# A change to a kernel

A Trainium2 kernel in Tile. Each change is traced through the code before it is run; then its result is given, and at the end why.

## The inputs

From the reference program:

~~~python
D_MODEL = 2048
BATCH = 1
SEQ = 512
DEPTH = 1
GRID_W = 64
R_HEADS = 16
R_HEAD_DIM = 64
R_WIDTH = R_HEADS * R_HEAD_DIM
DECAY_LORA = 64
ICLR_LORA = 64
A_Q_HEADS = 16
A_KV_HEADS = 4
A_HEAD_DIM = 64
A_GROUP = A_Q_HEADS // A_KV_HEADS
A_WIDTH = A_Q_HEADS * A_HEAD_DIM
A_KV_WIDTH = A_KV_HEADS * A_HEAD_DIM
AXIS_DIM = A_HEAD_DIM // 2
Q_BLOCK = 128
ROPE_THETA = 10000.0
N_BRANCHES = 2
NORM_EPS = 1e-6
GN_EPS = 64e-5
SHIFT_SIZES = (R_WIDTH, R_WIDTH, R_WIDTH, 2 * DECAY_LORA, 2 * ICLR_LORA)
SHIFT_WIDTH = 3 * R_WIDTH + 2 * DECAY_LORA + 2 * ICLR_LORA
REST_SIZES = (R_WIDTH, A_WIDTH, A_KV_WIDTH, A_KV_WIDTH, A_WIDTH, N_BRANCHES * D_MODEL)
D_IN = SHIFT_WIDTH + 2 * R_WIDTH // 2 * 1 + 2 * A_WIDTH + 2 * A_KV_WIDTH + N_BRANCHES * D_MODEL - R_WIDTH + R_WIDTH // 1 * 0
kernel_name = "hybrid_rwkv7_axial_gqa_gated_block"
_first_inputs = setup_inputs
_narrow_inputs = setup_inputs
~~~

The reference program's inputs, by name, type and shape:

~~~text
x: float32 [1, 512, 2048]
norm_g: float32 [1, 2048]
w_in: float32 [1, 2048, 11008]
shift_mu: float32 [1, 2, 3328]
w0: float32 [1, 2, 1024]
w_up: float32 [1, 2, 64, 1024]
a0: float32 [1, 2, 1024]
a_up: float32 [1, 2, 64, 1024]
k_k: float32 [1, 1024]
k_a: float32 [1, 1024]
r_k: float32 [1, 1024]
gn_w: float32 [1, 1024]
gn_b: float32 [1, 1024]
q_norm_g: float32 [1, 64]
k_norm_g: float32 [1, 64]
w_branch_rwkv: float32 [1, 1024, 2048]
w_branch_attn: float32 [1, 1024, 2048]
w_out: float32 [1, 2048, 2048]
final_norm_g: float32 [2048]
~~~

## The kernel

This version passes the check below.

~~~python
from contextlib import ExitStack, nullcontext
import numpy as np
import concourse.bass as bass
import concourse.tile as tile
from concourse import mybir
F32 = mybir.dt.float32
F32R = mybir.dt.float32r
AF = mybir.ActivationFunctionType
ALU = mybir.AluOpType
AX = mybir.AxisListType
PSUM = bass.MemoryType.PSUM
DRAM = bass.MemoryType.DRAM
T = 512
D = 2048
NKT = 16
C = 64
NC = T // C
NT = 8
NSTRIP = 86
HS = float(np.exp(-0.5))
NORM_EPS = 1e-6
GN_EPS = 64e-5
S_R, S_K, S_V, S_WD, S_AD, S_Z, S_Q, S_KA, S_VA, S_ZA, S_GR, S_GA = 0, 8, 16, 24, 25, 26, 34, 42, 44, 46, 54, 70
P_NG, P_MU0, P_MU1, P_W0, P_A0, P_KK, P_KA, P_RK, P_GW, P_GB, P_QG, P_KG = 0, 16, 42, 68, 84, 100, 108, 116, 124, 132, 140, 141
NPAR = 142
def constants():
    ident = np.eye(128, dtype=np.float32)
    s = np.arange(128)[:, None] % C
    t = np.arange(C)[None, :]
    mk = np.zeros((128, 2, 2, 2, C), np.float32)
    for d in range(2):
        strict = (t > s) if d == 0 else (t < s)
        incl = (t >= s) if d == 0 else (t <= s)
        mk[:, d, 0, 0], mk[:, d, 0, 1] = strict, incl
        mk[:, d, 1, 0], mk[:, d, 1, 1] = incl, strict
    reset = np.ones((128, T), np.float32)
    reset[:, ::C] = 0.0
    half = np.arange(128)[:, None] // C
    hs = (half == np.arange(2)[None, :]).astype(np.float32)
    blk = (half == np.arange(128)[None, :] // C).astype(np.float32)
    j = np.arange(32)[None, :]
    low = (np.arange(128)[:, None] % 32 > j).astype(np.float32)
    one = (np.arange(128)[:, None] % 32 == j).astype(np.float32)
    small = np.concatenate([ident, mk.reshape(128, 512), reset, hs, blk, low, one], axis=1)
    f32 = np.float32
    rows = T // 64
    row = np.repeat(np.arange(rows, dtype=f32), 64)
    col = np.tile(np.arange(64, dtype=f32), rows)
    freqs = (f32(10000.0) ** (-np.arange(0, 32, 2, dtype=f32) / f32(32))).astype(f32)
    ang = np.concatenate([row[:, None] * freqs, col[:, None] * freqs], axis=-1).astype(f32)
    cos, sin = np.cos(ang).astype(f32).T, np.sin(ang).astype(f32).T
    ch = (np.arange(128) % 64) // 2
    sign = np.where(np.arange(128) % 2 == 0, -1.0, 1.0).astype(f32)[:, None]
    rope = np.concatenate([cos[ch], sin[ch] * sign], axis=1)
    return np.ascontiguousarray(small), np.ascontiguousarray(rope)
K_ID, K_MK, K_RST, K_HS, K_BLK, K_LOW, K_ONE = 0, 128, 640, 1152, 1154, 1282, 1314
NCON = 1346
def layout(inputs):
    a = {n: np.asarray(v) for n, v in inputs.items()}
    cols = lambda v: v.reshape(-1, 128).T
    rep = lambda v: np.concatenate([v, v]).reshape(128, 1)
    mu = a["shift_mu"][0]
    par = np.concatenate([
        cols(a["norm_g"][0]), cols(mu[0]), cols(mu[1]),
        cols(a["w0"][0]), cols(a["a0"][0]),
        cols(a["k_k"][0]), cols(a["k_a"][0]), cols(a["r_k"][0]),
        cols(a["gn_w"][0]), cols(a["gn_b"][0]),
        rep(a["q_norm_g"][0]), rep(a["k_norm_g"][0])], axis=1)
    up = np.concatenate([a["w_up"][0], a["a_up"][0]])
    up = np.concatenate([up, up], axis=1)
    up = up.reshape(4, 128, NT, 128).transpose(2, 1, 0, 3)
    strips = lambda w, n: w.reshape(w.shape[0] // 128, 128, n, 128).transpose(2, 1, 0, 3)
    con, rope = constants()
    out = dict(
        x=a["x"][0], par=par, up=up,
        w_in=strips(a["w_in"][0], NSTRIP),
        wbr=strips(a["w_branch_rwkv"][0], 16),
        wba=strips(a["w_branch_attn"][0], 16),
        wo=a["w_out"][0].reshape(16, 128, 4, 512).transpose(2, 1, 0, 3),
        fg=np.broadcast_to(a["final_norm_g"][None], (128, D)),
        con=con, rope=rope)
    return {n: np.ascontiguousarray(v) for n, v in out.items()}
class Weave:
    UNIT = 217
    def __init__(self, dense):
        self.t = 0
        self.dense = dense
        self.tasks = []
        self.flags = {}
        self.seq = 0
    def flag(self, name, lag=0):
        self.flags[name] = self.t + lag
    def has(self, name):
        return name in self.flags and self.flags[name] <= self.t
    def add(self, prio, gen):
        self.tasks.append([prio, self.seq, self.t, None, gen])
        self.seq += 1
    def run(self, keep=False):
        while self.tasks or (not keep and not self.dense.empty()):
            ready = [k for k in self.tasks if k[2] <= self.t and (k[3] is None or self.has(k[3]))]
            if ready:
                k = min(ready)
                try:
                    cost, wait, need = next(k[4])
                    self.t += cost
                    k[2], k[3] = self.t + wait, need
                except StopIteration:
                    self.tasks.remove(k)
            elif self.dense.step(self):
                self.t += self.UNIT
            else:
                times = [k[2] for k in self.tasks if k[3] is None or k[3] in self.flags]
                times += [self.flags[k[3]] for k in self.tasks if k[3] in self.flags]
                times = [v for v in times if v > self.t]
                assert times, "stuck"
                self.t = min(times)
class Dense:
    AHEAD = 3
    def __init__(self, load, mult):
        self.load, self.mult = load, mult
        self.strips = []
        self.queue = []
        self.pending = None
    def add(self, spec, need=None):
        self.strips.append((need, spec))
    def empty(self):
        return not (self.strips or self.queue or self.pending)
    def _feed(self, weave):
        while len(self.queue) < self.AHEAD:
            if self.pending is None:
                for j, (need, spec) in enumerate(self.strips):
                    if need is None or weave.has(need):
                        del self.strips[j]
                        self.pending = [spec, 0]
                        if "pre" in spec:
                            spec["pre"]()
                        break
                else:
                    return
            spec, q = self.pending
            self.queue.append([spec, q, self.load(spec, q), 0])
            self.pending = [spec, q + 1] if q + 1 < spec["nq"] else None
    def step(self, weave):
        self._feed(weave)
        if not self.queue:
            return False
        part = self.queue[0]
        spec, q, w, j = part
        self.mult(spec, q, w, j)
        part[3] += 1
        if part[3] == 12:
            self.queue.pop(0)
            if q + 1 == spec["nq"]:
                spec["done"](spec["acc"])
                if "flag" in spec:
                    weave.flag(spec["flag"], 3000)
        return True
OPT = dict(manual=True, tls=True, sub="dve", subwait=50000, fwait=6000, gn=15000, u1=2000, u2=1000, c1=700, c2=700, c3=1150, fly=5, scale='pool', prb=4)
def context(nc):
    return tile.TileContext(nc, schedule_with_timeline_sim=OPT["tls"])
def emit(nc, tc, A, out, dbg=None):
    with (tc.manual_schedule(engines={mybir.EngineType.PE}) if OPT["manual"] else nullcontext()):
        emit_all(nc, tc, A, out, dbg)
def emit_all(nc, tc, A, out, dbg):
    ve, ac, po, pe, sp = nc.vector, nc.scalar, nc.gpsimd, nc.tensor, nc.sync
    def f(ap):
        return ap.bitcast(F32)
    def tap(name, ap):
        if dbg is not None and name in dbg:
            sp.dma_start(out=dbg[name], in_=ap)
    top = ExitStack()
    cp = top.enter_context(tc.tile_pool(name="cp", bufs=1))
    big = top.enter_context(tc.tile_pool(name="big", bufs=1))
    wp = top.enter_context(tc.tile_pool(name="wp", bufs=2))
    ps = top.enter_context(tc.tile_pool(name="ps", bufs=2, space=PSUM))
    dr = top.enter_context(tc.tile_pool(name="dr", bufs=1, space=DRAM))
    con = cp.tile([128, NCON], F32, name="con")
    par = cp.tile([128, NPAR], F32, name="par")
    ident = con[:, K_ID:K_ID + 128]
    mk = con[:, K_MK:K_MK + 512].rearrange("p (d e t) -> p d e t", d=2, e=2)
    rst = con[:, K_RST:K_RST + T]
    hs2 = con[:, K_HS:K_HS + 2]
    blk = cp.tile([128, 128], F32R, name="blk")
    der = cp.tile([128, 66], F32, name="der")
    mhalf = cp.tile([128, 16], F32, name="mhalf")
    c0 = der[:, 0:26]
    oka = der[:, 26:34]
    wah = der[:, 34:66]
    pc = lambda i: par[:, i:i + 1]
    ch = lambda ap: ap.rearrange("p (c t) -> p c t", t=C)
    lo_, hi_ = slice(0, 64), slice(64, 128)
    def rsqrt(dst, src, n):
        po.tensor_tensor(out=dst, in0=src, in1=mhalf[:, :n], op=ALU.pow)
    def split(dst_hi, dst_lo, src, eng=None):
        ac.copy(dst_hi, src)
        (eng or ve).tensor_tensor(out=dst_lo, in0=src, in1=f(dst_hi), op=ALU.subtract)
    fsp = dr.tile([NSTRIP - S_Z, 128, T], F32, name="fsp")
    osp = dr.tile([NT, 128, T], F32, name="osp")
    tsp = dr.tile([NT, 128, 4, T], F32, name="tsp")
    hh = big.tile([128, NKT, T], F32R, name="hh", tag="hi")
    hl = big.tile([128, NKT, T], F32R, name="hl", tag="lo")
    def load(spec, q):
        raw = wp.tile([128, 4, 128], F32, tag="raw", name="raw", bufs=4)
        sp.dma_start(out=raw, in_=spec["src"][:, q * 4:(q + 1) * 4, :])
        wh = wp.tile([128, 4, 128], F32R, tag="wh", name="wh", bufs=3)
        wl = wp.tile([128, 4, 128], F32R, tag="wl", name="wl", bufs=3)
        split(wh, wl, raw)
        return wh, wl
    def mult(spec, q, w, jj):
        j, u = jj // 3, jj % 3
        kt = q * 4 + j
        if kt == 0 and u == 0:
            spec["acc"] = ps.tile([128, T], F32, tag="acc", name="acc", bufs=2)
        acc, (xh, xl) = spec["acc"], spec["x"]
        last = kt == spec["nq"] * 4 - 1
        pe.matmul(acc, lhsT=w[1 if u == 2 else 0][:, j, :], rhs=(xl if u == 1 else xh)[:, kt, :],
                  start=(kt == 0 and u == 0), stop=(last and u == 2))
    dense = Dense(load, mult)
    W = Weave(dense)
    def strip(s, done, need=None, flag=None):
        spec = dict(src=A["w_in"][s], nq=4, x=(hh, hl), done=done)
        if flag:
            spec["flag"] = flag
        dense.add(spec, need)
    def shifted(acc, s, dst):
        ac.activation(dst, acc, AF.Copy, scale=c0[:, s:s + 1])
        ve.scalar_tensor_tensor(out=dst[:, 1:T], in0=acc[:, 0:T - 1], scalar=pc(P_MU0 + s), in1=dst[:, 1:T], op0=ALU.mult, op1=ALU.add)
        ve.scalar_tensor_tensor(out=dst[:, 0:T - 1], in0=acc[:, 1:T], scalar=pc(P_MU1 + s), in1=dst[:, 0:T - 1], op0=ALU.mult, op1=ALU.add)
    with tc.tile_pool(name="xp", bufs=1) as xp, tc.tile_pool(name="xps", bufs=3, space=PSUM) as xps:
        xt = []
        for tt in range(4):
            t_ = xp.tile([128, D], F32, name=f"x{tt}")
            sp.dma_start(out=t_, in_=A["x"][tt * 128:(tt + 1) * 128, :])
            xt.append(t_)
            if tt == 0:
                ac.dma_start(out=con, in_=A["con"])
                ac.dma_start(out=par, in_=A["par"])
        po.memset(mhalf, -0.5)
        ac.copy(blk, con[:, K_BLK:K_BLK + 128])
        ve.tensor_tensor(out=c0, in0=par[:, P_MU0:P_MU0 + 26], in1=par[:, P_MU1:P_MU1 + 26], op=ALU.add)
        ve.tensor_scalar(out=c0, in0=c0, scalar1=-1.0, scalar2=1.0, op0=ALU.mult, op1=ALU.add)
        ve.tensor_scalar(out=oka, in0=par[:, P_KA:P_KA + 8], scalar1=-1.0, scalar2=1.0, op0=ALU.mult, op1=ALU.add)
        ve.tensor_scalar(out=wah, in0=par[:, P_W0:P_W0 + 32], scalar1=0.5, scalar2=None, op0=ALU.mult)
        for tt in range(4):
            sq = xp.tile([128, D], F32, name="xsq", tag="xsq", bufs=1)
            ss = xp.tile([128, 2], F32, name=f"ss{tt}")
            ac.activation(sq, xt[tt], AF.Square, accum_out=ss[:, 0:1])
            ve.tensor_scalar(out=ss[:, 0:1], in0=ss[:, 0:1], scalar1=1.0 / D, scalar2=NORM_EPS, op0=ALU.mult, op1=ALU.add)
            rsqrt(ss[:, 1:2], ss[:, 0:1], 1)
            ve.tensor_scalar(out=xt[tt], in0=xt[tt], scalar1=ss[:, 1:2], scalar2=None, op0=ALU.mult)
        for kt in range(NKT):
            pt = xps.tile([128, T], F32, name="xT", tag="xT")
            for tt in range(4):
                pe.transpose(pt[:, tt * 128:(tt + 1) * 128], xt[tt][:, kt * 128:(kt + 1) * 128], ident)
            ac.activation(hh[:, kt, :], pt, AF.Copy, scale=pc(P_NG + kt))
            ve.scalar_tensor_tensor(out=hl[:, kt, :], in0=pt, scalar=pc(P_NG + kt), in1=f(hh[:, kt, :]), op0=ALU.mult, op1=ALU.subtract)
    ra = ExitStack()
    rw = ra.enter_context(tc.tile_pool(name="rw", bufs=1))
    pr_ = ra.enter_context(tc.tile_pool(name="psr", bufs=3, space=PSUM))
    def g_tile(nm):
        return pr_.tile([128, T], F32, tag="g", name=nm, bufs=3)
    def c_tile(nm):
        return pr_.tile([128, T], F32, tag="c", name=nm, bufs=3)
    AL = rw.tile([128, 2, NC, 2, 128], F32, name="AL")
    L2 = rw.tile([128, 2, NC, 2, 128], F32, name="L2")
    XP = rw.tile([128, 2, NC, 128], F32, name="XP")
    LQ = rw.tile([128, NC, 128], F32, name="LQ")
    po.memset(L2, 0.0)
    po.memset(XP, 0.0)
    po.memset(LQ, 0.0)
    L2b = L2.rearrange("p d c e (h t) -> p d c (e h) t", h=2)
    def temp(nm, dt=F32):
        return rw.tile([128, T], dt, name=nm, tag="e", bufs=4)
    st = rw.tile([128, 4, T], F32R, name="st", tag="lb")
    def lowrank_in(base, s):
        def done(acc):
            y = temp("lw")
            shifted(acc, s, y)
            if base == 0:
                ac.activation(y, y, AF.Tanh)
            for d in range(2):
                a0, b0 = (0, 64) if d == 0 else (64, 0)
                ac.copy(st[a0:a0 + 64, base + d], y[a0:a0 + 64])
                ve.tensor_tensor(out=st[b0:b0 + 64, base + d], in0=y[a0:a0 + 64], in1=f(st[a0:a0 + 64, base + d]), op=ALU.subtract)
        return done
    def lowrank():
        yield 0, 0, "ad"
        for i in range(NT):
            ur = rw.tile([128, 4, 128], F32, name="ur", tag="e", bufs=4)
            uh = rw.tile([128, 4, 128], F32R, name="uh", tag="e", bufs=4)
            ul = rw.tile([128, 4, 128], F32R, name="ul", tag="e", bufs=4)
            ac.dma_start(out=ur, in_=A["up"][i])
            split(uh, ul, ur)
            yield 0, 3000, None
            for j in range(4):
                pw = g_tile("pw")
                pe.matmul(pw, lhsT=uh[:, j, :], rhs=st[:, j], start=True, stop=False)
                pe.matmul(pw, lhsT=ul[:, j, :], rhs=st[:, j], start=False, stop=True)
                col = j * 8 + i
                la = temp("la0")
                ac.activation(la, pw, AF.Tanh, scale=0.5, bias=wah[:, col:col + 1])
                ac.dma_start(out=tsp[i, :, j], in_=la)
                yield 432, 600, None
            W.flag(f"low{i}", 3000)
        W.flag("low")
    rkv = {}
    def shift_strip(nm, i, s):
        def done(acc):
            dst = rw.tile([128, T], F32, name=nm, tag=nm)
            rkv[nm, i] = dst
            shifted(acc, s, dst)
        strip(s, done, need=None if i == 0 else f"B{i - 1}", flag=f"{nm}{i}")
    def filler(s):
        def done(acc):
            tg = wp.tile([128, T], F32, tag="tg", name="tg", bufs=2)
            if S_Q <= s < S_ZA:
                ac.copy(tg, acc)
            else:
                ac.activation(tg, acc, AF.Tanh, scale=0.5)
                if s < S_GR:
                    ve.scalar_tensor_tensor(out=tg, in0=tg, scalar=1.0, in1=acc, op0=ALU.add, op1=ALU.mult)
            ac.dma_start(out=fsp[s - S_Z], in_=tg)
        strip(s, done)
    fact = {}
    def stage_a(i):
        for nm in ("k", "r", "v"):
            yield 0, 0, f"{nm}{i}"
        yield 0, 0, f"low{i}"
        if i:
            yield 0, 0, f"B{i - 1}"
        k, r, v = rkv["k", i], rkv["r", i], rkv["v", i]
        la = rw.tile([128, 4, T], F32, name="la")
        sp.dma_start(out=la, in_=tsp[i])
        kk = rw.tile([128, T], F32, name="kk")
        sq = temp("sq")
        ac.activation(sq, k, AF.Square, scale=pc(P_KK + i))
        ac.activation(kk, k, AF.Copy, scale=pc(P_KK + i))
        yield 0, 1500, None
        pss = g_tile("pss")
        for tt in range(4):
            pe.matmul(pss[:, 2 * tt:2 * tt + 2], lhsT=sq[:, tt * 128:(tt + 1) * 128], rhs=hs2, start=True, stop=True)
        rs = rw.tile([128, 16], F32, name="rs")
        ve.tensor_scalar(out=rs[:, 0:8], in0=pss[:, 0:8], scalar1=1e-24, scalar2=None, op0=ALU.max)
        rsqrt(rs[:, 8:16], rs[:, 0:8], 8)
        rb = temp("rb").rearrange("p (t h c) -> p t h c", t=4, h=2)
        ve.tensor_copy(rb, rs[:, 8:16].rearrange("p (t h) -> p t h", h=2).unsqueeze(3).to_broadcast([128, 4, 2, C]))
        ve.tensor_scalar(out=la, in0=la, scalar1=0.5, scalar2=0.5, op0=ALU.mult, op1=ALU.add)
        yield 250, 4500, None
        prb = g_tile("prb")
        for tt in range(4):
            pe.transpose(prb[:, tt * 128:(tt + 1) * 128], rb[:, tt].rearrange("p h c -> p (h c)"), ident)
        ve.tensor_tensor(out=kk, in0=kk, in1=prb, op=ALU.mult)
        ks = rw.tile([128, T], F32, name="ks", bufs=2)
        dirs = []
        BK = rw.tile([128, 2, NC, 128], F32, name="BK", tag="bko")
        PC = rw.tile([128, 2, NC], F32, name="PC", bufs=2)
        for d in range(2):
            sg, a = la[:, d], la[:, 2 + d]
            cs = temp("cs0") if d == 0 else rw.tile([128, T], F32, name="cs1")
            ve.tensor_tensor_scan(cs, rst, sg, 0.0, ALU.mult, ALU.add)
            if d == 0:
                po.tensor_tensor(out=sg, in0=cs, in1=sg, op=ALU.subtract)
                ci, ce = cs, sg
            else:
                ve.tensor_tensor(out=ch(cs), in0=ch(cs)[:, :, C - 1:C].to_broadcast([128, NC, C]), in1=ch(cs), op=ALU.subtract)
                po.tensor_tensor(out=sg, in0=cs, in1=sg, op=ALU.add)
                ci, ce = sg, cs
            ke = ks if d == 0 else temp("ke1")
            ve.tensor_scalar(out=ke, in0=a, scalar1=pc(P_KA + i), scalar2=oka[:, i:i + 1], op0=ALU.mult, op1=ALU.add)
            po.tensor_tensor(out=ke, in0=ke, in1=k, op=ALU.mult)
            po.tensor_tensor(out=a, in0=a, in1=kk, op=ALU.mult)
            e2 = rw.tile([128, T], F32, name=f"e2{d}")
            ac.activation(e2, ci, AF.Exp, scale=-HS)
            ac.activation(ci, ci, AF.Exp, scale=HS)
            ac.activation(ce, ce, AF.Exp, scale=-HS)
            po.tensor_scalar(out=PC[:, d, :].unsqueeze(2), in0=ch(e2)[:, :, C - 1:C] if d == 0 else ch(e2)[:, :, 0:1],
                             scalar1=1.0, scalar2=0.0, op0=ALU.mult, op1=ALU.add)
            for src, s0 in ((a, 0), (ke, 1)):
                for h0 in (0, 64):
                    sl = s0 if h0 == 0 else 1 - s0
                    ve.tensor_tensor(out=BK[h0:h0 + 64, d, :, sl * C:(sl + 1) * C], in0=ch(src)[h0:h0 + 64], in1=ch(ci)[h0:h0 + 64], op=ALU.mult)
            dirs.append((ce, e2))
        po.tensor_tensor(out=ks, in0=ks, in1=ke, op=ALU.add)
        ve.scalar_tensor_tensor(out=ks, in0=r, scalar=pc(P_RK + i), in1=ks, op0=ALU.mult, op1=ALU.mult)
        fact[i] = (kk, ks, dirs, BK, PC)
        W.flag(f"A{i}", 6000)
        yield 428, 0, None
    def tile_task(i):
        yield 0, 0, f"A{i}"
        yield 0, 0, f"D{i - 1}" if i else "low"
        r, v = rkv["r", i], rkv["v", i]
        kk, ks, dirs, BK, PC = fact[i]
        for d in range(2):
            e1, e2 = dirs[d]
            for h0, eo, sl in ((0, 0, 0), (64, 1, 1)):
                ve.scalar_tensor_tensor(out=AL[h0:h0 + 64, d, :, eo, sl * C:(sl + 1) * C], in0=ch(kk)[h0:h0 + 64], scalar=-1.0,
                                        in1=ch(e1)[h0:h0 + 64], op0=ALU.mult, op1=ALU.mult)
            for h0, eo, sl in ((0, 0, 1), (64, 1, 0)):
                (po if d else ve).tensor_tensor(out=AL[h0:h0 + 64, d, :, eo, sl * C:(sl + 1) * C], in0=ch(r)[h0:h0 + 64], in1=ch(e2)[h0:h0 + 64], op=ALU.mult)
        yield 0, OPT['fwait'], None
        LB = rw.tile([128, 2, NC, C], F32, name="LB", tag="lb")
        for c in range(0, NC, 2):
            two = slice(c, c + 2)
            lr = []
            for eo in range(2):
                h0 = 64 * eo
                p_ = g_tile("lr").rearrange("p (d c t) -> p d c t", d=2, c=2)
                for d in range(2):
                    for j in range(2):
                        pe.matmul(p_[:, d, j, :], lhsT=BK[h0:h0 + 64, d, c + j, :], rhs=AL[h0:h0 + 64, d, c + j, eo, :], start=True, stop=True)
                lr.append(p_)
            m2 = lambda rows, eo, c0_, c1_: mk[rows, :, eo, c0_:c1_].unsqueeze(2).to_broadcast([64, 2, 2, c1_ - c0_])
            ac.copy(LB[lo_, :, two, :], lr[0][lo_, :, :, 0:C])
            ve.tensor_tensor(out=AL[hi_, :, two, 0, :], in0=lr[0][hi_], in1=m2(hi_, 0, 0, 128), op=ALU.mult)
            ve.tensor_tensor(out=L2[lo_, :, two, 0, C:128], in0=lr[0][lo_, :, :, C:128], in1=m2(lo_, 0, C, 128), op=ALU.mult)
            ac.copy(LB[hi_, :, two, :], lr[1][hi_, :, :, C:128])
            ve.tensor_tensor(out=AL[lo_, :, two, 1, :], in0=lr[1][lo_], in1=m2(lo_, 1, 0, 128), op=ALU.mult)
            ve.tensor_tensor(out=L2[hi_, :, two, 1, 0:C], in0=lr[1][hi_, :, :, 0:C], in1=m2(hi_, 1, 0, C), op=ALU.mult)
            yield 1720, 1000, None
        pv = g_tile("pv")
        for j in range(4):
            pe.transpose(pv[:, j * 128:(j + 1) * 128], v[:, j * 128:(j + 1) * 128], ident)
        VT = rw.tile([128, 4, 128], F32, name="VT", bufs=1)
        ac.copy(VT, pv.rearrange("p (j c) -> p j c", j=4))
        ch_, cl_ = temp("ch_", F32R), temp("cl_", F32R)
        split(ch_, cl_, ks, po)
        FT = rw.tile([128, 2, NC, 32], F32, name="FT", tag="ft")
        for q in range(4):
            b0 = (q % 2) * 32
            rows = slice(q * 32, q * 32 + 32)
            ve.transpose(FT[rows, 0], LB[rows, 0, :, b0:b0 + 32])
            ve.tensor_copy(FT[rows, 1], LB[rows, 1, :, b0:b0 + 32])
        B = rw.tile([128, 32, 32], F32, name="B")
        ve.transpose(B.rearrange("p t (u x) -> p t u x", u=2), FT.rearrange("p d c t -> p t (d c)").unsqueeze(2).to_broadcast([128, 32, 2, 2 * NC]))
        for q in range(4):
            rows = slice(q * 32, q * 32 + 32)
            ob, e0 = 32 - (q % 2) * 32, (q // 2) * 64
            ve.tensor_copy(LQ[rows, :, e0 + ob:e0 + ob + 32], LB[rows, q % 2, :, ob:ob + 32])
        tm = rw.tile([128, 256], F32, name="tm")
        se = ve if OPT["sub"] == "dve" else po
        for s in range(1, 31):
            n = 31 - s
            tv = tm[:, :n * s].rearrange("p (a b) -> p a b", b=n)
            se.tensor_tensor(out=tv, in0=B[:, 0:s, s:s + 1].to_broadcast([128, s, n]), in1=B[:, s:s + 1, s + 1:32].to_broadcast([128, s, n]), op=ALU.mult)
            se.tensor_tensor(out=B[:, 0:s, s + 1:32], in0=B[:, 0:s, s + 1:32], in1=tv, op=ALU.add)
        RR = rw.tile([128, 2, 2, NC, 32], F32, name="RR", tag="lb")
        Rs, RT = RR[:, 0], RR[:, 1]
        ve.transpose(RR.rearrange("p u d c t -> p t (u d c)"), B)
        wide = lambda ap: ap.unsqueeze(1).to_broadcast([128, 2 * NC, 32])
        Rf = Rs.rearrange("p d c t -> p (d c) t")
        ve.tensor_tensor(out=Rf, in0=Rf, in1=wide(con[:, K_LOW:K_LOW + 32]), op=ALU.mult)
        ve.tensor_tensor(out=Rf, in0=Rf, in1=wide(con[:, K_ONE:K_ONE + 32]), op=ALU.add)
        ve.transpose(RT.rearrange("p d c t -> p (d c t)"), Rs.rearrange("p d c t -> p (d c t)"))
        XX = rw.tile([128, 2, NC, 32], F32, name="XX", tag="ft")
        XA, XB = XX[:, 0], XX[:, 1]
        X, XT = (Rs, RT), (RT, Rs)
        for q in range(4):
            rows = slice(q * 32, q * 32 + 32)
            ve.tensor_copy(XA[rows], X[q % 2][rows, q % 2])
        for q in range(4):
            rows = slice(q * 32, q * 32 + 32)
            ve.tensor_copy(XB[rows], XT[1 - q % 2][rows, 1 - q % 2])
            for d in range(2):
                ac.copy(XP[rows, d, :, q * 32:(q + 1) * 32], XT[d][rows, d])
        for d in range(2):
            for g in range(2):
                tb = g_tile("tb").rearrange("p (c h t) -> p c h t", c=4, h=2)
                for j in range(4):
                    pe.transpose(tb[:, j].rearrange("p h t -> p (h t)"), BK[:, d, 4 * g + j, :], ident)
                ac.copy(L2b[:, d, 4 * g:4 * g + 4, 0:4:3, :], tb)
                yield 428, 700, None
        pcf = g_tile("pcf")
        pe.matmul(pcf, lhsT=blk, rhs=ch_, start=True, stop=False)
        pe.matmul(pcf, lhsT=blk, rhs=cl_, start=False, stop=True)
        ve.tensor_tensor(out=ks, in0=pcf, in1=v, op=ALU.mult)
        W.flag(f"B{i}")
        yield 432, OPT['subwait'], None
        pq = g_tile("pq").rearrange("p (c t) -> p c t", t=32)
        for c in range(NC):
            pe.matmul(pq[:, c, :], lhsT=LQ[:, c, :], rhs=XA[:, c, :], start=True, stop=True)
        for q in range(4):
            rows = slice(q * 32, q * 32 + 32)
            o0 = (q // 2) * 64 + 32 - (q % 2) * 32
            ac.copy(LQ[rows, :, o0:o0 + 32], pq[rows, 0:NC, :])
        yield 450, 1700, None
        px = g_tile("px").rearrange("p (c t) -> p c t", t=32)
        for c in range(NC):
            pe.matmul(px[:, c, :], lhsT=LQ[:, c, :], rhs=XB[:, c, :], start=True, stop=True)
        for q in range(4):
            rows = slice(q * 32, q * 32 + 32)
            o0 = (q // 2) * 64 + 32 - (q % 2) * 32
            ac.copy(XP[rows, q % 2, :, o0:o0 + 32], px[rows, 0:NC, :])
        yield 450, 0, None
        O = rw.tile([128, 2, 2 * NC, C], F32, name="O", tag="lb")
        SV = None
        for n in range(NC):
            cc = (n, NC - 1 - n)
            both = slice(n, 2 * NC - n, 2 * NC - 1 - 2 * n)
            if SV is None:
                SV = rw.tile([128, 2, 2, 2, C], F32, name="SV", bufs=2)
                po.memset(SV[0:64, :, 0, 0, :], 0.0)
                po.memset(SV[64:128, :, 1, 0, :], 0.0)
            for d in range(2):
                rv = (cc[d] % 2) * 64
                for eo, v0 in ((0, 64), (1, 0)):
                    src = VT[rv:rv + 64, cc[d] // 2, eo * C:(eo + 1) * C]
                    po.tensor_scalar(out=SV[v0:v0 + 64, d, eo], in0=src.unsqueeze(1).to_broadcast([64, 2, C]),
                                     scalar1=1.0, scalar2=0.0, op0=ALU.mult, op1=ALU.add)
            pa = c_tile("pa").rearrange("p (d e x) -> p d e x", d=2, e=4)
            for d in range(2):
                for eo in range(2):
                    pe.matmul(pa[:, d, eo, :], lhsT=AL[:, d, cc[d], eo, :], rhs=SV[:, d, eo, 0, :], start=True, stop=True)
            a0s = rw.tile([128, 2, C], F32, name="a0s", bufs=2)
            ac.copy(a0s[0:64], pa[0:64, :, 0, :])
            ac.copy(a0s[64:128], pa[64:128, :, 1, :])
            ac.copy(O[64:128, 0, both, :], pa[64:128, :, 0, :])
            ac.copy(O[0:64, 0, both, :], pa[0:64, :, 1, :])
            sd = rw.tile([128, 2, 2, C], F32, name="sd", bufs=2)
            if n < NC - 1:
                for d in range(2):
                    for eo in range(2):
                        h = slice(64 * eo, 64 * eo + 64)
                        po.tensor_scalar(out=sd[h, d, eo, :], in0=SV[h, d, eo, 0, :], scalar1=PC[h, d, cc[d]:cc[d] + 1], scalar2=0.0, op0=ALU.mult, op1=ALU.add)
            yield 450, OPT['c1'], None
            pu = c_tile("pu").rearrange("p (d x) -> p d x", d=8)
            for d in range(2):
                pe.matmul(pu[:, d, :], lhsT=XP[:, d, cc[d], :], rhs=a0s[:, d, :], start=True, stop=True)
            ac.copy(SV[0:64, :, 0, 1, :], pu[0:64, 0:2, :])
            ac.copy(SV[64:128, :, 1, 1, :], pu[64:128, 0:2, :])
            yield 225, OPT['c2'], None
            px2 = c_tile("px2").rearrange("p (d e x) -> p d e x", d=2, e=4)
            for d in range(2):
                for eo in range(2):
                    pe.matmul(px2[:, d, eo, :], lhsT=L2[:, d, cc[d], eo, :], rhs=SV[:, d, eo, 1, :], start=True, stop=True)
            if n < NC - 1:
                SN = rw.tile([128, 2, 2, 2, C], F32, name="SV", bufs=2)
                for d in range(2):
                    for eo in range(2):
                        h = slice(64 * eo, 64 * eo + 64)
                        ve.scalar_tensor_tensor(out=SN[h, d, eo, 0, :], in0=px2[h, d, eo, :], scalar=PC[h, d, cc[d]:cc[d] + 1], in1=sd[h, d, eo, :], op0=ALU.mult, op1=ALU.add)
                SV = SN
            ac.copy(O[64:128, 1, both, :], px2[64:128, :, 0, :])
            ac.copy(O[0:64, 1, both, :], px2[0:64, :, 1, :])
            if n < NC - 1:
                yield 450, OPT['c3'], None
        ve.tensor_tensor(out=O[:, 0], in0=O[:, 0], in1=O[:, 1], op=ALU.add)
        ow = ch(temp("ow"))
        ve.tensor_tensor(out=ow, in0=O[:, 0, 0:NC, :], in1=O[:, 0, NC:2 * NC, :], op=ALU.add)
        W.flag(f"D{i}")
        W.add(2, stage_e(i, ow, ks))
        yield 450, 0, None
    def stage_e(i, ow, ks):
        s8 = rw.tile([128, 32], F32, name="s8")
        ve.tensor_reduce(out=s8[:, 0:8], in_=ow, axis=AX.X, op=ALU.add)
        ve.tensor_scalar(out=s8[:, 8:16], in0=s8[:, 0:8], scalar1=-1.0 / C, scalar2=None, op0=ALU.mult)
        ve.tensor_tensor(out=ow, in0=ow, in1=s8[:, 8:16].unsqueeze(2).to_broadcast([128, NC, C]), op=ALU.add)
        os_ = ch(temp("os_"))
        ac.activation(os_, ow, AF.Square)
        ve.tensor_reduce(out=s8[:, 16:24], in_=os_, axis=AX.X, op=ALU.add)
        ve.tensor_scalar(out=s8[:, 16:24], in0=s8[:, 16:24], scalar1=1.0 / C, scalar2=GN_EPS, op0=ALU.mult, op1=ALU.add)
        rsqrt(s8[:, 24:32], s8[:, 16:24], 8)
        ve.tensor_tensor(out=ow, in0=ow, in1=s8[:, 24:32].unsqueeze(2).to_broadcast([128, NC, C]), op=ALU.mult)
        gc = temp("gc")
        yield 0, OPT['gn'], None
        for g in range(2):
            pg = g_tile("pg").rearrange("p (c e t) -> p c e t", c=4, e=2)
            for j in range(4):
                pe.transpose(pg[0:64, j].rearrange("p e t -> p (e t)"), ow[:, 4 * g + j, :], ident)
            for eo, h0 in ((1, 0), (0, 64)):
                ac.copy(ch(gc)[h0:h0 + 64, 4 * g:4 * g + 4, :], pg[0:64, :, eo, :])
            yield 428, 0, None
        sz = rw.tile([128, T], F32, name="sz", tag="sz")
        sp.dma_start(out=sz, in_=fsp[i])
        ve.scalar_tensor_tensor(out=gc, in0=gc, scalar=pc(P_GW + i), in1=ks, op0=ALU.mult, op1=ALU.add)
        ve.scalar_tensor_tensor(out=gc, in0=gc, scalar=pc(P_GB + i), in1=sz, op0=ALU.add, op1=ALU.mult)
        po.dma_start(out=osp[i], in_=gc)
        tap(f"og{i}", gc)
    strip(S_WD, lowrank_in(0, S_WD), flag="wd")
    strip(S_AD, lowrank_in(2, S_AD), flag="ad")
    for i in range(NT):
        for nm, s in (("k", S_K), ("r", S_R), ("v", S_V)):
            shift_strip(nm, i, s + i)
    for s in [S_Z + j for j in range(8)] + [S_KA, S_KA + 1, S_VA, S_VA + 1] + [S_Q + j for j in range(8)] + [S_ZA + j for j in range(8)] + [S_GR + j for j in range(32)]:
        filler(s)
    W.add(4, lowrank())
    for i in range(NT):
        W.add(3, stage_a(i))
        W.add(0, tile_task(i))
    W.run(keep=True)
    ra.close()
    oap = top.enter_context(tc.tile_pool(name="oap", bufs=1))
    oah = oap.tile([128, NT, T], F32R, name="oah")
    oal = oap.tile([128, NT, T], F32R, name="oal")
    aa = ExitStack()
    at = aa.enter_context(tc.tile_pool(name="at", bufs=1))
    pa_ = aa.enter_context(tc.tile_pool(name="psa", bufs=2, space=PSUM))
    rope = at.tile([128, 2, T], F32, name="rope")
    sp.dma_start(out=rope, in_=A["rope"].rearrange("p (u t) -> p u t", u=2))
    KH = at.tile([128, 4, T], F32R, name="KH")
    KL = at.tile([128, 4, T], F32R, name="KL")
    VS = at.tile([128, 4, 4, 2, C], F32R, name="VS")
    swap = [j ^ 1 for j in range(32)]
    def p_tile(nm, tag):
        return pa_.tile([128, T], F32, tag=tag, name=nm, bufs=2)
    def reload(s):
        t_ = at.tile([128, T], F32, name="re", tag="re", bufs=4)
        sp.dma_start(out=t_, in_=fsp[s - S_Z])
        return t_
    def head_square(x):
        sq = at.tile([128, T], F32, name="hsq", tag="hsq", bufs=2)
        ac.activation(sq, x, AF.Square)
        return sq
    def head_rsqrt(sq, nm):
        pss = p_tile("hss", "pt")
        for tt in range(4):
            pe.matmul(pss[:, 2 * tt:2 * tt + 2], lhsT=sq[:, tt * 128:(tt + 1) * 128], rhs=hs2, start=True, stop=True)
        rs = at.tile([128, 16], F32, name=nm, bufs=2)
        ve.tensor_scalar(out=rs[:, 0:8], in0=pss[:, 0:8], scalar1=1.0 / C, scalar2=NORM_EPS, op0=ALU.mult, op1=ALU.add)
        rsqrt(rs[:, 8:16], rs[:, 0:8], 8)
        return rs[:, 8:16]
    def rotate(x):
        sw = at.tile([128, T], F32, name="sw", tag="sw", bufs=2)
        ve.stream_shuffle(sw, x, swap)
        po.tensor_tensor(out=sw, in0=sw, in1=rope[:, 1], op=ALU.mult)
        ve.tensor_tensor(out=x, in0=x, in1=rope[:, 0], op=ALU.mult)
        ve.tensor_tensor(out=x, in0=x, in1=sw, op=ALU.add)
    def k_task(j):
        acc = reload(S_KA + j)
        sq = head_square(acc)
        kx = at.tile([128, T], F32, name="kx", tag="qx", bufs=2)
        ac.activation(kx, acc, AF.Copy, scale=pc(P_KG))
        yield 0, 3500, None
        rs = head_rsqrt(sq, "krs")
        rb = at.tile([128, 4, 2, C], F32, name="krb", tag="hsq", bufs=2)
        ve.tensor_copy(rb, rs.rearrange("p (t h) -> p t h", h=2).unsqueeze(3).to_broadcast([128, 4, 2, C]))
        yield 250, 4000, None
        prb = p_tile("kprb", "pt")
        for tt in range(4):
            pe.transpose(prb[:, tt * 128:(tt + 1) * 128], rb[:, tt].rearrange("p h c -> p (h c)"), ident)
        ve.tensor_tensor(out=kx, in0=kx, in1=prb, op=ALU.mult)
        rotate(kx)
        for e in range(2):
            h, n, m = 2 * j + e, slice(64 * e, 64 * e + 64), slice(64 - 64 * e, 128 - 64 * e)
            ac.copy(KH[n, h], kx[n])
            ac.copy(KH[m, h], kx[n])
            ve.tensor_tensor(out=KL[n, h], in0=kx[n], in1=f(KH[n, h]), op=ALU.subtract)
            ve.tensor_tensor(out=KL[m, h], in0=kx[n], in1=f(KH[n, h]), op=ALU.subtract)
        W.flag(f"K{j}", 6000)
        yield 428, 0, None
    def v_task(j):
        vx = reload(S_VA + j)
        yield 0, 3500, None
        pv = p_tile("avT", "pt")
        for kt in range(4):
            pe.transpose(pv[:, kt * 128:(kt + 1) * 128], vx[:, kt * 128:(kt + 1) * 128], ident)
        pv = pv.rearrange("p (k h c) -> p h k c", k=4, h=2)
        for e in range(2):
            ac.copy(VS[:, 2 * j + e, :, 0, :], pv[:, e])
            ve.tensor_tensor(out=VS[:, 2 * j + e, :, 1, :], in0=pv[:, e], in1=f(VS[:, 2 * j + e, :, 0, :]), op=ALU.subtract)
        yield 428, 0, None
    Qs, heads = {}, {}
    def q_task(i):
        yield 0, 0, f"U{8 * (i - 1) - 1}" if i >= 2 else "KV"
        acc = reload(S_Q + i)
        sq = head_square(acc)
        qx = at.tile([128, T], F32, name="qx", tag="qx", bufs=2)
        ac.activation(qx, acc, AF.Copy, scale=pc(P_QG))
        rotate(qx)
        QQ = []
        for e in range(2):
            n, m = slice(64 * e, 64 * e + 64), slice(64 - 64 * e, 128 - 64 * e)
            Q = at.tile([128, T], F32R, name="Q", bufs=4)
            ac.copy(Q[n], qx[n])
            ve.tensor_tensor(out=Q[m], in0=qx[n], in1=f(Q[n]), op=ALU.subtract)
            QQ.append(Q)
        yield 0, 3500, None
        rs = head_rsqrt(sq, "qrs")
        qs = at.tile([128, 16], F32, name="qs", bufs=2)
        ve.tensor_scalar(out=qs[:, 0:8], in0=rs, scalar1=C ** -0.5, scalar2=None, op0=ALU.mult)
        ve.tensor_scalar(out=qs[:, 8:16], in0=rs, scalar1=-(C ** -0.5), scalar2=None, op0=ALU.mult)
        Qs[i] = (QQ, qs, at.tile([128, T], F32, name="oa", bufs=2))
        W.flag(f"Q{i}", 5000)
        yield 250, 0, None
    def unit(u):
        i, e, tt = u // 8, u // 4 % 2, u % 4
        kv = (2 * i + e) // 4
        yield 0, 0, f"Q{i}"
        yield 0, 0, f"K{kv // 2}"
        if u >= OPT["fly"]:
            yield 0, 0, f"U{u - OPT['fly']}"
        QQ, qs, oa = Qs[i]
        Q = QQ[e]
        n = slice(64 * e, 64 * e + 64)
        tok = slice(tt * 128, (tt + 1) * 128)
        sc = p_tile("sc", "sc")
        pe.matmul(sc, lhsT=Q[:, tok], rhs=KH[:, kv], start=True, stop=False)
        pe.matmul(sc, lhsT=Q[:, tok], rhs=KL[:, kv], start=False, stop=True)
        st_ = at.tile([128, 4], F32, name="st_", bufs=6)
        ve.tensor_reduce(out=st_[:, 0:1], in_=sc, axis=AX.X, op=ALU.max)
        ve.tensor_tensor(out=st_[:, 1:2], in0=st_[:, 0:1], in1=qs[:, 8 + 2 * tt + e:9 + 2 * tt + e], op=ALU.mult)
        pr = at.tile([128, T], F32, name="pr", bufs=OPT["prb"])
        ac.activation(pr, sc, AF.Exp, scale=qs[:, 2 * tt + e:2 * tt + e + 1], bias=st_[:, 1:2], accum_out=st_[:, 2:3])
        ve.reciprocal(st_[:, 3:4], st_[:, 2:3])
        if OPT["scale"] == "pool":
            po.tensor_scalar(out=pr, in0=pr, scalar1=st_[:, 3:4], scalar2=0.0, op0=ALU.mult, op1=ALU.add)
        else:
            ve.tensor_scalar(out=pr, in0=pr, scalar1=st_[:, 3:4], scalar2=None, op0=ALU.mult)
        yield 432, OPT['u1'], None
        pt = p_tile("pT", "pt")
        for kt in range(4):
            pe.transpose(pt[:, kt * 128:(kt + 1) * 128], pr[:, kt * 128:(kt + 1) * 128], ident)
        ph = at.tile([128, T], F32R, name="ph", bufs=2)
        pl = at.tile([128, T], F32R, name="pl", bufs=2)
        split(ph, pl, pt)
        yield 428, OPT['u2'], None
        if tt == 0:
            heads[i, e] = p_tile("po", "po")
        pout = heads[i, e]
        for w_, p_ in ((0, ph), (1, pl)):
            for kt in range(4):
                pe.matmul(pout[:, tok], lhsT=VS[:, kv, kt].rearrange("p u c -> p (u c)"), rhs=p_[:, kt * 128:(kt + 1) * 128],
                          start=(w_ == 0 and kt == 0), stop=(w_ == 1 and kt == 3))
        if tt == 3:
            ov = at.tile([64, T], F32, name="ov", bufs=1)
            ac.copy(ov, pout[64:128])
            ve.tensor_tensor(out=oa[n], in0=pout[0:64], in1=ov, op=ALU.add)
            if e == 1:
                sz = reload(S_ZA + i)
                po.tensor_tensor(out=oa, in0=oa, in1=sz, op=ALU.mult)
                split(oah[:, i], oal[:, i], oa)
                tap(f"oa{i}", oa)
                if i == NT - 1:
                    W.flag("oa", 6000)
        W.flag(f"U{u}")
        yield 432, 0, None
    def kv_task():
        for j in range(2):
            yield from k_task(j)
            yield from v_task(j)
        W.flag("KV")
    W.add(0, kv_task())
    for i in range(NT):
        W.add(3, q_task(i))
    for u in range(64):
        W.add(10 + u, unit(u))
    W.run(keep=True)
    aa.close()
    br = aa.enter_context(tc.tile_pool(name="br", bufs=1))
    oq = br.tile([128, 2 * NT, T], F32R, name="oq")
    sa = br.tile([128, NKT, T], F32, name="sa")
    for i in range(NT):
        og = br.tile([128, T], F32, name="og", bufs=2)
        po.dma_start(out=og, in_=osp[i])
        split(oq[:, i], oq[:, NT + i], og, po)
    mm, gates = [], {}
    def share(d, src, x, s, last):
        def pre():
            t_ = br.tile([128, T], F32, name="tgm", bufs=3)
            po.dma_start(out=t_, in_=fsp[s - S_Z + d])
            gates[s, d] = t_
        def done(acc):
            tg = gates[s, d]
            if last and not mm:
                mm.append(big.tile([128, NKT, T], F32R, name="mh", tag="hi"))
                mm.append(big.tile([128, NKT, T], F32R, name="ml", tag="lo"))
            if not last:
                ve.scalar_tensor_tensor(out=sa[:, d], in0=tg, scalar=1.0, in1=acc, op0=ALU.add, op1=ALU.mult)
            else:
                ve.scalar_tensor_tensor(out=tg, in0=tg, scalar=1.0, in1=acc, op0=ALU.add, op1=ALU.mult)
                po.tensor_tensor(out=tg, in0=tg, in1=sa[:, d], op=ALU.add)
                split(mm[0][:, d], mm[1][:, d], tg)
                tap(f"m{d}", tg)
        dense.add(dict(src=src[d], nq=2, x=x, done=done, pre=pre))
    for d in range(NKT):
        share(d, A["wba"], (oah, oal), S_GA, False)
    for d in range(NKT):
        share(d, A["wbr"], (oq[:, 0:NT], oq[:, NT:2 * NT]), S_GR, True)
    W.run()
    aa.close()
    mh, ml = mm
    with tc.tile_pool(name="fo", bufs=1) as fo, tc.tile_pool(name="psf", bufs=6, space=PSUM) as pf:
        fg = fo.tile([128, D], F32, name="fg")
        sp.dma_start(out=fg, in_=A["fg"])
        res = [fo.tile([128, D], F32, name=f"res{tt}") for tt in range(4)]
        sqs = fo.tile([128, 4, 8], F32, name="sqs")
        for tt in range(4):
            sp.dma_start(out=res[tt], in_=A["x"][tt * 128:(tt + 1) * 128, :])
        for e in range(4):
            new = lambda: pf.tile([128, T], F32, tag="of", name="of", bufs=6)
            old = lambda: ps.tile([128, T], F32, tag="acc", name="acc", bufs=2)
            accs = [new(), new(), new(), new()] if e % 2 == 0 else [new(), new(), old(), old()]
            for dt in range(NKT):
                raw = wp.tile([128, 4, 128], F32, name="raw", tag="raw", bufs=4)
                rawf = raw.rearrange("p a b -> p (a b)")
                sp.dma_start(out=rawf, in_=A["wo"][e, :, dt, :])
                wh = wp.tile([128, 4, 128], F32R, tag="wh", name="wh", bufs=3)
                wl = wp.tile([128, 4, 128], F32R, tag="wl", name="wl", bufs=3)
                split(wh, wl, raw)
                whf, wlf = wh.rearrange("p a b -> p (a b)"), wl.rearrange("p a b -> p (a b)")
                for tt in range(4):
                    tok = slice(tt * 128, (tt + 1) * 128)
                    pe.matmul(accs[tt], lhsT=mh[:, dt, tok], rhs=whf, start=(dt == 0), stop=False)
                    pe.matmul(accs[tt], lhsT=mh[:, dt, tok], rhs=wlf, start=False, stop=False)
                    pe.matmul(accs[tt], lhsT=ml[:, dt, tok], rhs=whf, start=False, stop=(dt == NKT - 1))
            for tt in range(4):
                part = res[tt][:, e * 512:(e + 1) * 512]
                ve.scalar_tensor_tensor(out=part, in0=accs[tt], scalar=0.25, in1=part, op0=ALU.mult, op1=ALU.add)
                jk = fo.tile([128, T], F32, name="junk", bufs=2)
                ac.activation(jk, part, AF.Square, accum_out=sqs[:, tt, e:e + 1])
        for tt in range(4):
            s_ = sqs[:, tt]
            ve.tensor_reduce(out=s_[:, 4:5], in_=s_[:, 0:4], axis=AX.X, op=ALU.add)
            ve.tensor_scalar(out=s_[:, 5:6], in0=s_[:, 4:5], scalar1=1.0 / D, scalar2=NORM_EPS, op0=ALU.mult, op1=ALU.add)
            rsqrt(s_[:, 6:7], s_[:, 5:6], 1)
            ve.scalar_tensor_tensor(out=res[tt], in0=res[tt], scalar=s_[:, 6:7], in1=fg, op0=ALU.mult, op1=ALU.mult)
            sp.dma_start(out=out[tt * 128:(tt + 1) * 128, :], in_=res[tt])
    top.close()
def kernel(**inputs):
    import concourse.bacc as bacc
    from concourse.bass_utils import run_bass_kernel_spmd
    arrays = layout(inputs)
    nc = bacc.Bacc("TRN2", target_bir_lowering=False, num_devices=1)
    feed, A = {}, {}
    for n, v in arrays.items():
        feed[f"in_{n}_dram"] = v
        A[n] = nc.dram_tensor(f"in_{n}_dram", v.shape, mybir.dt.from_np(v.dtype), kind="ExternalInput").ap()
    out = nc.dram_tensor("out_0_dram", (T, D), F32, kind="ExternalOutput").ap()
    with context(nc) as tc:
        emit(nc, tc, A, out)
    r = run_bass_kernel_spmd(nc, [feed], core_ids=[0])
    return r.results[0]["out_0_dram"].reshape(1, T, D)
~~~

## The check

Each version is built for the chip and then run in the instruction-level simulator with its race detector on. The run must end, and the outputs must be finite and agree with the reference within bounds. A version can fail by a data race, a semaphore race, a deadlock, NaN or inf, wrong values, a read of memory that it has not written, or a refusal by the build. The simulator fills memory that was never written with NaN and refuses most reads of bytes that still belong to an earlier tile. Tile gives a tile its slot at its first write; tiles of one tag take their slots in the order in which the code first writes them, while other ready work may be reordered; a deadlock over slots is found when the kernel is built. The race detector takes semaphore waits and drains, with what follows from them, as order. Queue order serves between TensorE's matmuls and transposes, except in the row-tile case below; on another engine it does not order a compute instruction's write after an earlier compute instruction's read, whatever the distance. It also counts as data races, when nothing orders them, two engines on one PSUM bank and 32-partition quadrant, reads included; two matmuls from different row tiles of one tiling mode into one bank and quadrant; and two Pool instructions in which different Q7 cores both read or both write the same 16 partitions, the cores being counted from each operand's start partition. A wait on an engine's compute instruction covers its earlier compute instructions. Most reads of SBUF or PSUM bytes last written under another tensor's name are refused, padding included.

## Change 1, to the kernel above

~~~diff
--- before.py
+++ after.py
@@ -82,12 +82,22 @@
     return {n: np.ascontiguousarray(v) for n, v in out.items()}
 class Weave:
     UNIT = 217
+    LAG = 100
     def __init__(self, dense):
         self.t = 0
         self.dense = dense
         self.tasks = []
         self.flags = {}
         self.seq = 0
+        self.free = {}
+    def after(self, cost, *ops):
+        t = self.t + cost
+        for eng, dur in ops:
+            if eng:
+                t = max(t, self.free.get(eng, 0))
+                self.free[eng] = t + dur
+            t += dur + self.LAG
+        return t - self.t - cost
     def flag(self, name, lag=0):
         self.flags[name] = self.t + lag
     def has(self, name):
@@ -138,6 +148,7 @@
                 else:
                     return
             spec, q = self.pending
+            weave.after(0, ("a", 480), ("v", 600))
             self.queue.append([spec, q, self.load(spec, q), 0])
             self.pending = [spec, q + 1] if q + 1 < spec["nq"] else None
     def step(self, weave):
@@ -155,7 +166,7 @@
                 if "flag" in spec:
                     weave.flag(spec["flag"], 3000)
         return True
-OPT = dict(manual=True, tls=True, sub="dve", subwait=50000, fwait=6000, gn=15000, u1=2000, u2=1000, c1=700, c2=700, c3=1150, fly=5, scale='pool', prb=4)
+OPT = dict(manual=True, tls=True, sub="dve", subwait=50000, fwait=6000, gn=15000, u1=0, u2=0, c1=700, c2=700, c3=1150, fly=5, scale='pool', prb=4)
 def context(nc):
     return tile.TileContext(nc, schedule_with_timeline_sim=OPT["tls"])
 def emit(nc, tc, A, out, dbg=None):
@@ -705,14 +716,14 @@
             po.tensor_scalar(out=pr, in0=pr, scalar1=st_[:, 3:4], scalar2=0.0, op0=ALU.mult, op1=ALU.add)
         else:
             ve.tensor_scalar(out=pr, in0=pr, scalar1=st_[:, 3:4], scalar2=None, op0=ALU.mult)
-        yield 432, OPT['u1'], None
+        yield 432, W.after(432, ("v", 670), ("a", 760), ("v", 80), ("p", 800)) + OPT["u1"], None
         pt = p_tile("pT", "pt")
         for kt in range(4):
             pe.transpose(pt[:, kt * 128:(kt + 1) * 128], pr[:, kt * 128:(kt + 1) * 128], ident)
         ph = at.tile([128, T], F32R, name="ph", bufs=2)
         pl = at.tile([128, T], F32R, name="pl", bufs=2)
         split(ph, pl, pt)
-        yield 428, OPT['u2'], None
+        yield 428, W.after(428, ("a", 480), ("v", 600)) + OPT["u2"], None
         if tt == 0:
             heads[i, e] = p_tile("po", "po")
         pout = heads[i, e]
~~~

### Trace

1. The diff by hunk.
 - `Weave` gains `LAG = 100`, `self.free` and `after(cost, *ops)`. These are Python bookkeeping with no tiles.
 - `Dense._feed` calls `weave.after(0, ("a", 480), ("v", 600))` before each `load`, which moves the modelled free times of "a" and "v".
 - `OPT` sets `u1=0, u2=0`.
 - `unit` stage 1 yields a modelled wait in place of 2000.
 - `unit` stage 2 yields a modelled wait in place of 1000.
 - No operand, shape or tag changes. What changes is the order in which unit stages are emitted, and so the TensorE program order, because `manual_schedule(engines={mybir.EngineType.PE})` fixes that engine to code order.

2. Does `after` return the right quantity? It starts from `self.t + cost` and returns `t - self.t - cost`. `run` then does `self.t += cost` and `k[2] = self.t + wait`. The expression in the yield is evaluated during `next`, before that increment, so `k[2]` is the modelled end time. The value is never negative.

3. Can `run` hit `assert times, "stuck"`? A unit that is in one of the modelled waits has `k[3]` None, so its time enters `times`. Longer waits cannot empty that list.

4. Can units overtake each other, so that `pout = heads[i, e]` is read before the `tt == 0` unit sets it?
 - `free["p"]` grows by at least 800 per stage 1 and `free["v"]` by at least 600 per stage 2, so within each stage the end times rise with u.
 - Where two units are ready together, priority `10 + u` picks the lower one.
 - Stage 3 therefore keeps unit order, and `heads` is set in time.

5. Slots to test against the new order: `sc` 2, `pt` 2, `po` 2, `pr` 4, `ph` 2, `pl` 2, `st_` 6. `fly=5` lets units u..u+4 be open at once. Only `U{u-5}` gates a new unit, and it is flagged in stage 3 of unit u-5.

6. `pr`, with five stage 1 blocks in a row.
 - The fifth `pr` waits for unit 0's transposes. Those follow unit 4's `sc` matmuls on TensorE.
 - The matmuls of unit 4 need the `sc` slot of unit 2, whose exp writes the third `pr` slot, which is free.
 - TensorE therefore reaches unit 0's transposes, and no cycle forms here.

7. How many stage 2 blocks can precede the first stage 3? The old numbers come first: stage 2 costs 428 and stage 3 is ready 1000 later. Starting at S, unit u is ready again at S+1428. Even with all ready, only u+1, u+2 and u+3 start before that (at S+428, S+856, S+1284). At S+1712 stage 3 of u has the lowest priority number and goes first, so at most four pT tiles precede it.

8. The new numbers, for the first batch, counted from the moment Q0 lets unit 0 in, with the engines free.
 - Unit 0 stage 1: v 432–1102, a 1202–1962, v 2062–2142, p 2242–3042, end 3142. Now free a=1962 and v=2142.
 - Unit 1 is called at 432. Its first v must start at 2142, so every time is 1710 later and it ends at 4852.
 - Units 2, 3 and 4 follow at once, being ready with cost 432 each. They end at 6562, 8272 and 9982. Now free a=8802 and v=8982.
 - Unit 0 stage 2 is called at about 3142. Its "a" operation is queued behind unit 4's reservation: a 8802–9282, v 9382–9982, end 10082.
 - Stage 2 of units 1, 2, 3 and 4 becomes ready at 4852, 6562, 8272 and 9982, all before 10082.
 The model appends reservations at the tail and never uses earlier gaps, so stage 3 of unit 0 comes behind all five stage 2 blocks.

9. The margin is only 100. Does dense work alter it?
 - With no dense work left, `self.t = min(times)` lands exactly on 9982, and unit 4 goes first.
 - With dense steps of 217, a step may jump over the window 9982–10082, and then unit 0 goes first in that batch.
 - If a `_feed` load falls between the stage 1 group and unit 0's stage 2, it takes a 8802–9282 and v 9382–9982. Unit 0's stage 2 is then a 9282–9762, v 9982–10582, end 10682. The window widens to 700, wider than any dense step.
 - The pattern repeats: finishing stage 3 blocks admit the next five units nearly together, about a dozen times over 64 units. Missing the window every time is unlikely. How much dense work remains at that point cannot be read off exactly.

10. What does TensorE do with five pT tiles before the first stage 3? The lines are `pt = p_tile("pT", "pt")` (2 slots), `split(ph, pl, pt)` with `ph` and `pl` at `bufs=2`, and stage 3's `pe.matmul(pout[:, tok], ... rhs=p_[...])`.
 - pT0 and pT1 take both `pt` slots. Their splits fill ph0/pl0 and ph1/pl1 and release the slots.
 - pT2 and pT3 take the slots. Split 2 needs the `ph` slot of unit 0, freed only by unit 0's stage 3 matmuls. Split 3 needs that of unit 1.
 - pT4 needs a `pt` slot, and both are held by pT2 and pT3.
 - Unit 0's stage 3 matmuls stand behind pT4's transposes in TensorE's fixed order.
 The cycle is: pT4 waits for split 2, split 2 for stage 3 of unit 0, and stage 3 of unit 0 for pT4.

11. Could another engine's reordering break it? The scalar and vector work may move, but the splits lack destination slots wherever they are placed, and TensorE order is manual. The Trainium skill's TensorE page says matmuls start and complete in program order. Nothing frees `ph`.

12. `hss` in `head_rsqrt` also uses tag `pt`, and `q_task` has priority 3 and starts for i=2 after U7. If it lands after four pT tiles with no stage 3 between, it closes the same cycle with only four units. This is a second way in.

13. Other places: `po` is taken in unit order, and `oa`, `Q` and `qs` are still gated by `U{8 * (i - 1) - 1}`. The first `W.run` has no unit tasks, and there the new `after` calls do not touch `t`, so that phase is emitted as before. Data dependences remain tracked, and no race appears.

14. Weighing: the new waits place stage 3 behind five stage 2 blocks, while `pt` and `ph` together hold four. The forecast is a slot deadlock found while the kernel is built. The remaining doubt is the narrow timing margin in each batch.

Verdict before the run: it deadlocks (chance of passing: 10 in 100).

### Result

The version deadlocked.

~~~text
DeadlockException: Deadlock detected!
Tile re_12977 (needed by I-12978, InstDMACopy from kernel.py::618) is waiting for a slot of tag 're' (without tag= or offset=, a tile's tag is its name) of pool 'at' (bufs=4); all of that tag's slots are held by re_11943, re_12324, re_12604, re_12609.
Tile hsq_12611 (needed by I-12612, InstActivation from kernel.py::622) is waiting for a slot of tag 'hsq' (without tag= or offset=, a tile's tag is its name) of pool 'at' (bufs=2); all of that tag's slots are held by hsq_11950, hsq_12331.
Tile qx_12613 (needed by I-12614, InstActivation from kernel.py::678) is waiting for a slot of tag 'qx' (without tag= or offset=, a tile's tag is its name) of pool 'at' (bufs=2); all of that tag's slots are held by qx_11952, qx_12333.
Tile Q_11962 (needed by I-11963, InstTensorCopy from kernel.py::684) is waiting for a slot of tag 'Q' (without tag= or offset=, a tile's tag is its name) of pool 'at' (bufs=4); all of that tag's slots are held by Q_11461, Q_11475, Q_11478, Q_11959.
Tile ph_11667 (needed by I-11669, InstTensorCopy from kernel.py::206) is waiting for a slot of tag 'ph' (without tag= or offset=, a tile's tag is its name) of pool 'at' (bufs=2); all of that tag's slots are held by ph_11631, ph_11646.
Tile pT_11698 (needed by I-11699, InstMatmult from kernel.py::722) is waiting for a slot of tag 'pt' of pool 'psa' (bufs=2); all of that tag's slots are held by pT_11662, pT_11677.
Tile wh_11827 (needed by I-11829, InstTensorCopy from kernel.py::206) is waiting for a slot of tag 'wh' (without tag= or offset=, a tile's tag is its name) of pool 'wp' (bufs=3); all of that tag's slots are held by wh_11621, wh_11657, wh_11693.
Tile raw_12101 (needed by I-12102, InstDMACopy from kernel.py::215) is waiting for a slot of tag 'raw' (without tag= or offset=, a tile's tag is its name) of pool 'wp' (bufs=4); all of that tag's slots are held by raw_11825, raw_11862, raw_12014, raw_12062.
[cut]
~~~

## Trying a fix

Step 10 found it: ph_11667 waits on ph_11631 and ph_11646, pT_11698 on pT_11662 and pT_11677. The zeroed `u1`/`u2` and modelled waits set it off. Stage 2 of unit u must follow stage 3 of u-2; gating there also covers `hss` in step 12.

~~~diff
--- before.py
+++ after.py
@@ -717,5 +717,5 @@
         else:
             ve.tensor_scalar(out=pr, in0=pr, scalar1=st_[:, 3:4], scalar2=None, op0=ALU.mult)
-        yield 432, W.after(432, ("v", 670), ("a", 760), ("v", 80), ("p", 800)) + OPT["u1"], None
+        yield 432, W.after(432, ("v", 670), ("a", 760), ("v", 80), ("p", 800)) + OPT["u1"], f"U{u - 2}" if u >= 2 else None
         pt = p_tile("pT", "pt")
         for kt in range(4):
~~~

Each `ph`/`pl` slot now has its releasing matmuls earlier in TensorE order, so every split can run and free its `pt` slot. The oldest open unit always has its flag, so `run` cannot stick. Exp of unit v-2 needs the `pr` slot of v-6, whose transposes `U{v-5}` guarantees. Unit order and `heads` stay intact. The remaining risk is a different fault exposed by the changed order of dense work, which seems small. Chance of passing: 89 in 100.

The patched version passed the check.

The run confirms that the cycle is gone and that no other fault showed in the check; the patched version was not run on a chip. The patch cures the fault and keeps the modelled waits. It gives up transposes of a third or fourth unit ahead of the oldest stage 3. "Stage 2 of unit u must follow stage 3 of u-2" is too strong: by the slot counts, `U{u - 3}` would also cover `hss`.

## Why change 1 failed

The rule comes from the code: TensorE keeps emission order under `manual_schedule`, so the matmuls that free a slot have to be emitted before any TensorE instruction that cannot start without that slot. Before the change no yield stated this order. The fixed `OPT['u2']` of 1000 kept a fifth pT tile out, since at most four stage 2 blocks could start before the first stage 3.

On a chip. The build stops while the instructions are being ordered, so no program exists and nothing reaches a chip.

The trace in hindsight. Steps 7, 8 and 10 decided it: 428, 856 and 1284 fall below 1428, giving four blocks before; 9982 against 10082 gives five now. Recounted, these numbers hold, as does the 10682 of step 9. In step 7, "has the lowest priority number" is true only among the units: a ready `q_task`, at priority 3, goes before stage 3. It emits no pT tile, so the count of four stands. Step 5 is false in "Only `U{u-5}` gates a new unit": the yields on `Q{i}` and the K flag gate it too; the cycle does not depend on this. The result settles step 9's doubt about the margin: at least one batch emitted five pT tiles first. The second way in of step 12, `hss` after four pT tiles, is not reported; the patched version lacks it, since `U{u - 2}` allows at most two open stage 2 blocks. Step 9 gave no amount of remaining dense work; the `wh` ids between the `ph` and `pT` ids show that some remained.

To carry over. When a change alters the waits in an emission scheduler, count how many producer stages can be emitted before the first consumer stage on the engine with fixed order, and compare that with the slots summed along the chain of tiles between them (here `pt` then `ph`, four; `pl`, filled by the same split as `ph`, adds none), counting any other user of those tags, such as `hss` here.
